# A change to a kernel

A Trainium2 kernel in Tile. Each change is traced through the code before it is run; then its result is given, and at the end why.

## The inputs

From the reference program:

~~~python
D_MODEL = 1024
BATCH = 1
SEQ = 1024
DEPTH = 1
HEAD_DIM = 64
ATTN_HEADS = D_MODEL // 2 // HEAD_DIM
RWKV_HEADS = D_MODEL // 2 // HEAD_DIM
ATTN_WIDTH = ATTN_HEADS * HEAD_DIM
RWKV_WIDTH = RWKV_HEADS * HEAD_DIM
ATTN_BRANCHES = ((128, 1), (512, 4), (2048, 16))
DECAY_LORA = 64
AAA_LORA = 64
GATE_LORA = 128
RWKV_PROJ = 3 * RWKV_WIDTH + DECAY_LORA + AAA_LORA + GATE_LORA
IN_PROJ = 3 * ATTN_WIDTH + RWKV_PROJ
D_FF = 4 * D_MODEL
NORM_EPS = 1e-6
GN_EPS = HEAD_DIM * 1e-5
NEG_INF = -1e30
kernel_name = 'hybrid_dilated_attn_rwkv7_encoder'
_first_inputs = setup_inputs
~~~

The reference program's inputs, by name, type and shape:

~~~text
x: float32 [1, 1024, 1024]
ln1_g: float32 [1, 1024]
w_in: float32 [1, 1024, 3328]
q_norm_g: float32 [1, 64]
k_norm_g: float32 [1, 64]
tshift_prev: float32 [1, 1792]
tshift_next: float32 [1, 1792]
rwkv_w0: float32 [1, 2, 512]
rwkv_w2: float32 [1, 2, 64, 512]
rwkv_a0: float32 [1, 2, 512]
rwkv_a2: float32 [1, 2, 64, 512]
rwkv_g2: float32 [1, 128, 512]
rwkv_k_k: float32 [1, 512]
rwkv_k_a: float32 [1, 512]
rwkv_r_k: float32 [1, 8, 64]
rwkv_gn_w: float32 [1, 512]
rwkv_gn_b: float32 [1, 512]
w_out: float32 [1, 1024, 1024]
ln2_g: float32 [1, 1024]
w_up: float32 [1, 1024, 4096]
w_down: float32 [1, 4096, 1024]
~~~

## The kernel

This version passes the check below. Parts that the changes do not touch are left out, as marked.

~~~python
import math
from contextlib import ExitStack, contextmanager
import concourse.bass as bass
import concourse.tile as tile
from concourse import mybir
from concourse._compat import with_exitstack
F32 = mybir.dt.float32
F32R = mybir.dt.float32r
AF = mybir.ActivationFunctionType
ALU = mybir.AluOpType
AX = mybir.AxisListType
PSUM = bass.MemoryType.PSUM
DRAM = bass.MemoryType.DRAM
P = 128
S = 1024
D = 1024
NK = 8
HD = 64
C = 64
NCH = 16
DECAY = math.exp(-0.5)
NORM_EPS = 1e-6
GN_EPS = HD * 1e-5
VEC = {}
_o = 0
for _n, _w in (("g1", 8), ("g2n", 8), ("sp", 14), ("sn", 14), ("a0f", 4), ("a0b", 4), ("kk", 4), ("ka", 4),
               ("rk", 4), ("gnw", 4), ("gnb", 4), ("qg", 1), ("kg", 1)):
    VEC[_n] = (_o, _w)
    _o += _w
NVEC = _o
CST = {}
_o = 0
for _n, _w in (("ident", 128), ("trif", 128), ("trib", 128), ("blk", 128), ("blk2", 2), ("one2", 2),
               ("id2", 64), ("gmf0", 128), ("gmf1", 128), ("gmb0", 128), ("gmb1", 128), ("nmf", 64), ("nmb", 64)):
    CST[_n] = (_o, _w)
    _o += _w
NCST = _o
NATT = 8 * 896 + 512
@with_exitstack
def tile_trunk(ctx: ExitStack, tc: tile.TileContext, xT, w_in, w_o, w_up, w_dn, vecs, w2w0, a2, g2, cst, att,
               outT, dbg=None):
    nc = tc.nc
    dbg = dbg or {}
    @contextmanager
    def ahead(n):
        p = tc.cur_priority
        tc.cur_priority = max(p - n, 0)
        start = tc.cur_priority
        yield
        tc.cur_priority = p + tc.cur_priority - start
    def r2f(ap):
        return ap.bitcast(F32)
    cp = ctx.enter_context(tc.tile_pool(name="cp", bufs=1))
    dr = ctx.enter_context(tc.tile_pool(name="dr", bufs=1, space=DRAM))
    vt = cp.tile([P, NVEC], F32, name="vt")
    nc.scalar.dma_start(vt, vecs)
    ct = cp.tile([P, NCST], F32, name="ct")
    nc.scalar.dma_start(ct, cst)
    def V(n, i=0):
        o, w = VEC[n]
        return vt[:, o + i:o + i + 1]
    def K(n):
        o, w = CST[n]
        return ct[:, o:o + w]
    ident = K("ident")
    qh_dr = [dr.tile([P, S], F32, name=f"qh_dr{p}") for p in range(4)]
    ql_dr = [dr.tile([P, S], F32, name=f"ql_dr{p}") for p in range(4)]
    kh_dr = [dr.tile([P, S], F32, name=f"kh_dr{p}") for p in range(4)]
    kl_dr = [dr.tile([P, S], F32, name=f"kl_dr{p}") for p in range(4)]
    v_dr = [dr.tile([2, S, 65], F32, name=f"v_dr{p}") for p in range(4)]
    rec_dr = [dr.tile([P, NCH, 4, 512], F32, name=f"rec_dr{d}") for d in range(2)]
    vt_dr = dr.tile([P, NCH, 4, 64], F32, name="vt_dr")
    bon_dr = dr.tile([P, 4, S], F32, name="bon_dr")
    g_dr = dr.tile([P, 4, S], F32, name="g_dr")
    cat_dr = [dr.tile([P, S], F32, name=f"cat_dr{i}") for i in range(4)]
    LC = cp.tile([P, 2, NCH, 4], F32, name="LC")
    H = [slice(0, 64), slice(64, 128)]
    c0 = cp.tile([P, 14], F32, name="c0")
    nc.vector.tensor_add(c0, vt[:, VEC["sp"][0]:VEC["sp"][0] + 14], vt[:, VEC["sn"][0]:VEC["sn"][0] + 14])
    nc.vector.tensor_scalar(c0, c0, -1.0, 1.0, ALU.mult, ALU.add)
    def split_w(raw, hi, lo):
        nc.scalar.copy(hi, raw)
        nc.vector.tensor_sub(lo, raw, r2f(hi))
    def mm3(ps, lh, ll, rh, rl, start, stop):
        nc.tensor.matmul(ps, lh, rh, start=start, stop=False)
        nc.tensor.matmul(ps, lh, rl, start=False, stop=False)
        nc.tensor.matmul(ps, ll, rh, start=False, stop=stop)
    def rsqrt_small(out, src, scale, eps_t):
        nc.scalar.activation(out, src, AF.Sqrt, bias=eps_t, scale=scale)
        nc.vector.reciprocal(out, out)
    eps = cp.tile([P, 4], F32, name="eps")
    for i, e in enumerate((NORM_EPS, 1e-12, GN_EPS)):
        nc.vector.memset(eps[:, i:i + 1], e)
    def v3(t):
        return t.rearrange("p (c x) -> p c x", x=64)
    def head_inv(sq, scale, e, sp, pp):
        pss = pp()
        for t in range(sq.shape[1] // P):
            nc.tensor.matmul(pss[:, 2 * t:2 * t + 2], sq[:, t * P:(t + 1) * P], K("blk2"), start=True, stop=True)
        n = sq.shape[1] // P * 2
        rn = sp.tile([P, n], F32, name="rn", tag="rn")
        nc.vector.tensor_scalar(rn, pss[:, 0:n], scale, e, ALU.mult, ALU.add)
        nc.vector.reciprocal(rn, rn)
        return rn
    def head_rep(rn, sp, pp):
        rx = sp.tile([P, 8, 64], F32, name="rx", tag="rx")
        nc.scalar.activation(rx, rn.rearrange("p (i o) -> p i o", o=1).to_broadcast([P, 8, 64]), AF.Sqrt)
        psb = pp()
        for t in range(4):
            nc.tensor.transpose(psb[:, t * P:(t + 1) * P], rx[:, 2 * t:2 * t + 2].rearrange("p h x -> p (h x)"), ident)
        return psb
    hv = cp.tile([P, 8], F32, name="hv")
    for i, n in enumerate(("a0f", "a0b")):
        o, w = VEC[n]
        nc.vector.tensor_scalar(hv[:, i * 4:i * 4 + 4], vt[:, o:o + 4], 0.5, None, ALU.mult)
    hka = cp.tile([P, 8], F32, name="hka")
    nc.vector.tensor_scalar(hka[:, 0:4], vt[:, VEC["ka"][0]:VEC["ka"][0] + 4], 0.5, None, ALU.mult)
    nc.vector.tensor_scalar(hka[:, 4:8], vt[:, VEC["ka"][0]:VEC["ka"][0] + 4], -0.5, 1.0, ALU.mult, ALU.add)
    qg8 = cp.tile([P, 1], F32, name="qg8")
    rstd = cp.tile([P, 16], F32, name="rstd")[:, 0:8]
    nc.vector.tensor_scalar(qg8, V("qg"), HD ** -0.5, None, ALU.mult)
    id2 = K("id2").rearrange("p (o x) -> p o x", o=1)
    def mats(t, h):
        return t.rearrange("(i b) x -> i (b x)", b=4)[:, 0:4096].rearrange("i (j t) -> j i t", t=64)[:, h * 8:h * 8 + 8]
    def diag(t):
        return t[:, 0:1024].rearrange("q (j x) -> q j x", x=64)[:, :, 0:16]
    def in_proj():
        with ExitStack() as st:
            st2 = st.enter_context(ExitStack())
            hp = st2.enter_context(tc.tile_pool(name="hp", bufs=1, reuse_waits="tile"))
            s1 = st.enter_context(ExitStack())
            pa = [st2.enter_context(tc.tile_pool(name="pa", bufs=3, space=PSUM, reuse_waits="tile"))]
            pq_ = [lambda: pa[0].tile([P, 512], F32, name="psq", tag="acc")]
            pm = s1.enter_context(tc.tile_pool(name="pm", bufs=2, side="right", space=PSUM, reuse_waits="tile"))
            pg = s1.enter_context(tc.tile_pool(name="pg", bufs=2, side="right", space=PSUM, reuse_waits="tile"))
            pd = s1.enter_context(tc.tile_pool(name="pd", bufs=1, side="right", space=PSUM, reuse_waits="tile"))
            def pp():
                return pm.tile([P, 512], F32, name="pse", tag="m")
            def pq():
                return pq_[0]()
            hh = [hp.tile([P, S], F32R, name=f"hh{k}") for k in range(NK)]
            hl = [hp.tile([P, S], F32R, name=f"hl{k}") for k in range(NK)]
            acc = hp.tile([P, S], F32, name="acc")
            wp = st2.enter_context(tc.tile_pool(name="wp", bufs=2, reuse_waits="tile"))
            order = [24, 16, 12, 20]
            plan = [[25,17,13,21],[18,14,22],[19,15,23],[0,4,8,1,5,2,6,3,7,9,10,11]]
            for q in plan:
                order += q
            raws = [None] * 3
            def prefetch():
                i = len(raws)
                if i < len(order):
                    r = []
                    for j in range(2):
                        raw = wp.tile([P, 4, P], F32, name="raw")
                        nc.sync.dma_start(raw, w_in[order[i]][:, 4 * j:4 * j + 4])
                        r.append(raw)
                    raws.append(r)
            early = [[pa[0].tile([P, 512], F32, name="ps_u", tag="acc") for _ in range(2)],
                     [pa[0].tile([P, 512], F32, name="ps_u", tag="acc"), pd.tile([P, 512], F32, name="ps_u", tag="psd")],
                     [pg.tile([P, 512], F32, name="ps_u", tag="psg") for _ in range(2)]]
            with tc.tile_pool(name="xp", bufs=2, side="right", reuse_waits="tile") as xp:
                wx = []
                def weights(i, q):
                    w = [xp.tile([P, NK, P], dt, name=n + str(i), bufs=1) for n, dt in (("wr", F32), ("wxh", F32R), ("wxl", F32R))]
                    for j in range(2):
                        ks = slice(4 * j, 4 * j + 4)
                        q.dma_start(w[0][:, ks], w_in[order[i]][:, ks])
                    wx.append(w)
                def products(i, k):
                    for hf in range(2):
                        sl = slice(hf * 512, (hf + 1) * 512)
                        mm3(early[i][hf], wx[i][1][:, k], wx[i][2][:, k], hh[k][:, sl], hl[k][:, sl], k == 0, k == NK - 1)
                weights(0, nc.gpsimd)
                for k in range(NK):
                    xt = xp.tile([P, S], F32, name="xt", bufs=3)
                    nc.sync.dma_start(xt, xT[k * P:(k + 1) * P, :])
                    if k in (2,4):
                        weights(len(wx), nc.sync)
                    sq = xp.tile([P, S], F32, name="sq")
                    nc.scalar.activation(hh[k], xt, AF.Copy, scale=V("g1", k))
                    nc.vector.scalar_tensor_tensor(hl[k], xt, V("g1", k), r2f(hh[k]), ALU.mult, ALU.subtract)
                    if k == 0:
                        nc.scalar.activation(acc, xt, AF.Square)
                    else:
                        nc.scalar.activation(sq, xt, AF.Square)
                        nc.vector.tensor_add(acc[:, 0:512], acc[:, 0:512], sq[:, 0:512])
                        nc.gpsimd.tensor_add(acc[:, 512:S], acc[:, 512:S], sq[:, 512:S])
                    for i, at in enumerate((0, 2, 4)):
                        if k == at:
                            for j in range(2):
                                ks = slice(4 * j, 4 * j + 4)
                                split_w(wx[i][0][:, ks], wx[i][1][:, ks], wx[i][2][:, ks])
                            for kk in range(k if i < 2 else 2):
                                products(i, kk)
                        if k >= at and i < 2:
                            products(i, k)
                zt = xp.tile([P, S], F32, name="zt", tag="sq")
                nc.gpsimd.memset(zt, 0.0)
                tdr = []
                for i in range(4):
                    td = dr.tile([64, 1040], F32, name=f"td{i}")
                    nc.scalar.dma_start(td[:, 0:1024], zt[0:64])
                    nc.scalar.dma_start(td[:, 1024:1040], zt[0:64, 0:16])
                    tdr.append(td)
                prefetch()
                psr = pp()
                for t in range(8):
                    nc.tensor.matmul(psr[:, 2 * t:2 * t + 2], acc[:, t * P:(t + 1) * P], K("one2"), start=True, stop=True)
                rsqrt_small(rstd, psr[:, 0:16].rearrange("p (t x) -> p t x", x=2)[:, :, 0], 1.0 / D, eps[:, 0:1])
                rep = acc
                for hf in range(2):
                    psb = pp()
                    for t in range(4):
                        nc.tensor.matmul(psb[:, t * P:(t + 1) * P], rstd[:, hf * 4 + t:hf * 4 + t + 1].to_broadcast([P, P]),
                                         ident, start=True, stop=True)
                    nc.vector.tensor_copy(rep[:, hf * 512:(hf + 1) * 512], psb)
                for k in range(2, NK):
                    products(2, k)
            tqs = [st2.enter_context(tc.tile_pool(name="tq", bufs=1, reuse_waits="tile"))]
            up = s1.enter_context(tc.tile_pool(name="up", bufs=1, side="right", reuse_waits="tile"))
            tw = up.tile([P, S], F32R, name="tw")
            xa = up.tile([P, S], F32R, name="xa")
            ones = up.tile([33, P], F32R, name="ones")
            w0s = up.tile([33, 2, P], F32R, name="w0s")
            nc.vector.tensor_scalar(ones, ident[0:33], 0.0, 1.0, ALU.mult, ALU.add)
            nc.vector.tensor_scalar(w0s.rearrange("p d c -> p (d c)"), ct[0:33, 0:2 * P], 0.0, None, ALU.mult)
            npr = [0]
            def proj(c, evac):
                i = npr[0]
                assert order[i] == c
                npr[0] += 1
                if i < 3:
                    for hf in range(2):
                        evac(hf, early[i][hf])
                    return
                ws = []
                for raw in raws[i]:
                    wh = wp.tile([P, 4, P], F32R, name="wh", bufs=4)
                    wl = wp.tile([P, 4, P], F32R, name="wl", bufs=4)
                    split_w(raw, wh, wl)
                    ws.append((wh, wl))
                prefetch()
                pss = []
                for hf in range(2):
                    sl = slice(hf * 512, (hf + 1) * 512)
                    ps = pa[0].tile([P, 512], F32, name="ps_u", tag="acc")
                    for k in range(NK):
                        wh, wl = ws[k // 4]
                        mm3(ps, wh[:, k % 4], wl[:, k % 4], hh[k][:, sl], hl[k][:, sl], k == 0, k == NK - 1)
                        if k % 2 == 1:
                            yield
                    evac(hf, ps)
            def u_tile(c):
                ur = up.tile([P, S + 2], F32, name="ur")
                nc.gpsimd.memset(ur[:, 0:1], 0.0)
                nc.gpsimd.memset(ur[:, S + 1:S + 2], 0.0)
                def evac(hf, ps):
                    nc.vector.tensor_mul(ur[:, 1 + hf * 512:1 + (hf + 1) * 512], ps, rep[:, hf * 512:(hf + 1) * 512])
                yield from proj(12 + c, evac)
                us = up.tile([P, S], F32, name="us", bufs=6)
                nc.scalar.activation(us, ur[:, 1:S + 1], AF.Copy, scale=c0[:, c:c + 1])
                nc.vector.scalar_tensor_tensor(us, ur[:, 0:S], V("sp", c), us, ALU.mult, ALU.add)
                nc.vector.scalar_tensor_tensor(us, ur[:, 2:S + 2], V("sn", c), us, ALU.mult, ALU.add)
                return us
            def qk_tile(p, which):
                def evac(hf, ps):
                    sl = slice(hf * 512, (hf + 1) * 512)
                    tq = tqs[hf % len(tqs)]
                    qc = tq.tile([P, 512], F32, name="qc")
                    nc.vector.tensor_mul(qc, ps, rep[:, sl])
                    sq = tq.tile([P, 512], F32, name="qsq", tag="qt")
# ... lines 273 to 276 left out
                    hi = tq.tile([P, 512], F32R, name="qhi", tag="qt")
                    nc.scalar.copy(hi, qc)
                    lo = tq.tile([P, 512], F32R, name="qlo")
# ... lines 280 to 283 left out
            def v_tile(p):
                def evac(hf, ps):
                    sl = slice(hf * 512, (hf + 1) * 512)
                    tq = tqs[hf % len(tqs)]
                    vc = tq.tile([P, 512], F32, name="vc", tag="qc")
# ... lines 289 to 292 left out
                    vn = tq.tile([P, 4, 2, 65], F32, name="vn", tag="qt")
# ... lines 294 to 298 left out
            def dense():
                for c in order:
                    if c >= 12:
                        T[c - 12] = yield from u_tile(c - 12)
                    elif c >= 8:
                        yield from v_tile(c - 8)
                    else:
                        yield from qk_tile(c % 4, c // 4)
                    T.setdefault(c - 12, None)
                    yield
                    if c == 25:
                        yield from gates()
            T = {}
            filler = dense()
            credit = [0.0]
            def until(c):
                while c not in T:
                    next(filler)
            def drive(g, rate):
                while True:
                    try:
                        with ahead(0):
                            next(g)
                    except StopIteration as e:
                        return e.value
                    credit[0] += rate
                    while credit[0] >= 1.0:
                        credit[0] -= 1.0
                        next(filler, None)
# ... lines 328 to 346 left out
            def gates():
# ... lines 348 to 350 left out
                for p in range(4):
                    g2t = up.tile([P, P], F32, name="g2t")
                    nc.sync.dma_start(g2t, g2[:, p * P:(p + 1) * P])
                    for hf in range(2):
# ... lines 355 to 357 left out
                        gt = tqs[0].tile([P, 512], F32, name="gt", tag="qc")
# ... lines 359 to 361 left out
            def per_half(w):
                p, hf, kr, vr = w["p"], w["hf"], w["kr"], w["vr"]
                sl = slice(hf * 512, hf * 512 + 512)
                sq = up.tile([P, 512], F32, name="sq", tag="tm")
                nc.scalar.activation(sq, kr[:, sl], AF.Square, scale=V("kk", p))
                rn = head_inv(sq, 1.0, 1e-12, up, pp)
                kkn = w["kkn"] = up.tile([P, 512], F32, name="kkn")
                nc.vector.scalar_tensor_tensor(kkn, kr[:, sl], V("kk", p), head_rep(rn, up, pp), ALU.mult, ALU.mult)
                yield
                VT = up.tile([P, 8, 64], F32, name="VT", tag="rx")
# ... lines 372 to 379 left out
                om = w["om"] = up.tile([P, 4, 2, P], F32, name="om")
# ... lines 381 to 391 left out
            def unit_a(u, w, d):
# ... lines 393 to 395 left out
                th = up.tile([P, 512], F32, name="th")
# ... lines 397 to 401 left out
                EE = up.tile([P, 8, 65], F32, name="EE")
                Ei = up.tile([P, 8, 64], F32, name="Ei")
# ... lines 404 to 415 left out
                al = up.tile([P, 8, 2, 64], F32, name="al")
                bk = up.tile([P, 8, 3, 64], F32, name="bk")
# ... lines 418 to 420 left out
                kt = up.tile([P, 512], F32, name="kt", bufs=2)
                nc.scalar.activation(kt, th, AF.Identity, bias=hka[:, 4 + p:5 + p], scale=hka[:, p:p + 1])
                tm = up.tile([P, 512], F32, name="tm", tag="tm")
# ... lines 424 to 433 left out
                gd = dr.tile([64, 1040], F32, name=f"gd{u}")
                Gs = []
                for h in range(2):
                    G = up.tile([P, 8, P], F32, name="G", bufs=2)
                    Gs.append(G)
                    gm = K(f"gm{'fb'[d]}{h}").rearrange("p (o x) -> p o x", o=1)
                    for g in range(2):
                        ps = pg.tile([P, 4, P], F32, name="psg")
# ... lines 442 to 448 left out
                bks = up.tile([P, 8, 2, 64], F32, name="bks")
# ... lines 450 to 453 left out
                for h in range(2):
                    ps = pg.tile([P, 8, 64], F32, name="psb", tag="psg")
# ... lines 456 to 459 left out
                BK = up.tile([P, 8, 2, 64], F32, name="BK", tag="bks")
# ... lines 461 to 463 left out
                MP = up.tile([64, 16, 16], F32, name="MP")
                nc.sync.dma_start(MP, diag(gd))
                Ab = up.tile([P, 8, 64], F32, name="Ab")
# ... lines 467 to 471 left out
                Tt = up.tile([64, 16, 16], F32, name="Tt")
                Tp = up.tile([64, 16, 16], F32, name="Tp")
                nc.gpsimd.memset(Tt, 0.0)
                nc.gpsimd.memset(Tt.rearrange("p a b -> p (a b)")[:, 0:256:17], 1.0)
                for s in range(1, 16):
                    t = s if d == 0 else 15 - s
                    rs = slice(0, s) if d == 0 else slice(16 - s, 16)
                    tmp = up.tile([64, 16, 16], F32, name="stmp")
# ... lines 480 to 483 left out
                t16 = up.tile([P, 8, 64], F32, name="t16")
                t16t = up.tile([P, 8, 64], F32, name="t16t", bufs=2)
# ... lines 486 to 490 left out
            def unit_c(v):
                d, Ab, t16, t16t = v["d"], v["Ab"], v["t16"], v["t16t"]
                def prod(L, R):
                    ps = v3(pd.tile([P, 512], F32, name="psd"))
                    for c in range(8):
                        for h in range(2):
                            nc.tensor.matmul(ps[H[h], c], L[H[h], c], R[H[h], c], start=True, stop=True)
                        if c % 4 == 3:
                            yield
                    return ps
                nmask = K("nmb" if d else "nmf").rearrange("p (o x) -> p o x", o=1).to_broadcast([P, 8, 64])
                Nb = up.tile([P, 8, 64], F32, name="Nb")
                ps = yield from prod(Ab, t16)
                nc.vector.tensor_mul(Nb, ps, nmask)
                Y = t16t
                for it in range(3):
                    ps = yield from prod(Nb, Y)
                    if it < 2:
                        Y = up.tile([P, 8, 64], F32, name="Yt", bufs=2)
                        nc.vector.tensor_add(Y, ps, t16t)
                    else:
                        TF = up.tile([P, 8, 64], F32, name="TF", tag="Yt", bufs=2)
                        nc.vector.scalar_tensor_tensor(TF, ps, -1.0, t16t, ALU.mult, ALU.subtract)
                nc.sync.dma_start(rec_dr[d][:, v["cs"], v["p"], 448:512], TF)
            def bonus(w):
                p, hf, rr, vr = w["p"], w["hf"], w["rr"], w["vr"]
                sl = slice(hf * 512, hf * 512 + 512)
                bo, k1 = w["kt"]
                nc.gpsimd.tensor_add(bo, bo, k1)
                nc.vector.scalar_tensor_tensor(bo, bo, V("rk", p), rr[:, sl], ALU.mult, ALU.mult)
                ps = pp()
                nc.tensor.matmul(ps, K("blk"), bo, start=True, stop=True)
                yield
                nc.vector.tensor_mul(vr[:, sl], ps, vr[:, sl])
                nc.sync.dma_start(bon_dr[:, p, sl], vr[:, sl])
# ... lines 526 to 534 left out
            for p in range(4):
# ... lines 536 to 538 left out
                wr = up.tile([P, 4, P], F32, name="wr", tag="tm")
# ... lines 540 to 542 left out
                wb = up.tile([33, 2, P], F32, name="wb")
                for z in range(2):
                    nc.sync.dma_start(wb[32 * z:32 * z + 1], w2w0[:, 64:65, ps_].rearrange("d k c -> k d c"))
                wh = up.tile([P, 4, P], F32R, name="wh2")
                wl = up.tile([64, 4, P], F32R, name="wl2")
                nc.scalar.copy(wh, wr)
                nc.vector.tensor_sub(wl, wr[0:64], r2f(wh[0:64]))
                wbh = up.tile([33, 2, P], F32R, name="wbh")
# ... lines 551 to 564 left out
    class Attention:
        def __init__(self, st):
            self.a1 = st.enter_context(tc.tile_pool(name="a1", bufs=1, reuse_waits="tile"))
            self.pA = st.enter_context(tc.tile_pool(name="pA", bufs=1, space=PSUM, reuse_waits="tile"))
            self.into = None
            self.mult = self.a1.tile([P, 512], F32, name="mult")
            nc.sync.dma_start(self.mult, att[:, 7168:7680])
        def ptile(self, shape, name, tag="s", bufs=2):
            return self.pA.tile(shape, F32, name=name, tag=tag, bufs=bufs)
        @staticmethod
        def load(a1, bufs, p, h):
            w = {}
            qh = w["qh"] = a1.tile([P, S + 64], F32R, name="qh", bufs=bufs)
            ql = w["ql"] = a1.tile([P, S + 64], F32R, name="ql", bufs=bufs)
            kk = w["kk"] = a1.tile([P, S + 128], F32R, name="kk", bufs=bufs)
# ... lines 580 to 583 left out
            vA = a1.tile([P, 8, 65], F32, name="vA", bufs=bufs)
            nc.sync.dma_start(vA, v_dr[p][h].rearrange("(t p) c -> p t c", p=P))
            vB = a1.tile([P, 8, 65], F32, name="vB", bufs=bufs)
# ... lines 587 to 591 left out
        def bias(self, i):
            t = self.a1.tile([P, 896], F32, name="bias", bufs=2)
            nc.sync.dma_start(t, att[:, i * 896:(i + 1) * 896])
            return t
        def head(self, h, w, bias, OA, OB):
# ... lines 597 to 605 left out
            def scores(blocks, O, js):
                ps = self.ptile([P, 2, 256], "ps_s")
                sb = a1.tile([P, 2, 256], F32, name="sb", bufs=2)
# ... lines 609 to 619 left out
            for g in range(4):
# ... lines 621 to 630 left out
                pts = a1.tile([P, 4, P], F32, name="pts", bufs=2)
# ... lines 632 to 643 left out
            for c in range(4):
# ... lines 645 to 650 left out
                pts = a1.tile([P, 2, 256], F32, name="ptsb", tag="pts", bufs=2)
# ... lines 652 to 659 left out
        def pieces(self, nxt):
            late = None
            bias = self.bias(0)
            for p in range(4):
                self.p = p
                OA = self.a1.tile([P, 8, 132], F32, name="OA", bufs=2)
                OB = self.a1.tile([P, 8, 132], F32, name="OB", bufs=2)
# ... lines 667 to 684 left out
        def exchange(self, p, OA, OB):
            obd = dr.tile([S, 132], F32, name=f"obd{p}")
            for i in range(2):
                (nc.gpsimd if p == 3 else nc.sync).dma_start(obd[i * 512:(i + 1) * 512].rearrange("(p c) f -> p c f", c=4),
                                  OB[:, i * 4:(i + 1) * 4, :])
            (nc.gpsimd if p == 3 else nc.sync).dma_start(OB[:, 0:7, :], obd[64:960].rearrange("(j p) f -> p j f", p=P))
            (nc.gpsimd if p == 3 else nc.sync).dma_start(OB[0:64, 7, :], obd[960:1024])
            (nc.gpsimd if p == 3 else nc.sync).dma_start(OB[64:128, 7, :], obd[0:64])
        def finish(self, p, OA, OB):
# ... lines 694 to 696 left out
            mt = a1.tile([P, 8, 2], F32, name="mt")
            wA = a1.tile([P, 8, 2], F32, name="wA")
            wB = a1.tile([P, 8, 2], F32, name="wB")
            dn = a1.tile([P, 8, 2], F32, name="dn")
# ... lines 701 to 711 left out
            def bc(t):
                return t.rearrange("p j (h o) -> p j h o", o=1).to_broadcast([P, 8, 2, 64])
            on = a1.tile([P, 8, 2, 64], F32, name="on")
# ... lines 715 to 717 left out
            for hf in range(2):
# ... lines 719 to 723 left out
                if hf == 1:
                    parts.append((slice(0, 64), slice(448, 512)))
                if p == 3:
                    fh, fl = self.into
                    for to, fr in parts:
                        nc.scalar.copy(fh[:, to], ps[:, fr])
                        nc.vector.tensor_sub(fl[:, to], ps[:, fr], r2f(fh[:, to]))
                    continue
                aT = a1.tile([P, 512], F32, name="aT")
                nc.scalar.copy(aT, ps)
                for to, fr in parts:
                    (nc.gpsimd if p == 3 else nc.sync).dma_start(cat_dr[p][:, to], aT[:, fr])
    def mixers(st, st2, filler, T, tqs, pq_):
        left = st.enter_context(ExitStack())
        right = st.enter_context(ExitStack())
        pa = right.enter_context(tc.tile_pool(name="pa2", bufs=1, side="right", space=PSUM, reuse_waits="tile"))
        def pbank():
            return pa.tile([P, 512], F32, name="psb_", tag="acc")
        rt = right.enter_context(tc.tile_pool(name="rt", bufs=1, side="right", reuse_waits="tile"))
        sc = right.enter_context(tc.tile_pool(name="sc", bufs=2, side="right", reuse_waits="tile"))
        pC = right.enter_context(tc.tile_pool(name="pC", bufs=1, side="right", space=PSUM, reuse_waits="tile"))
        y = rt.tile([P, 8, 4, P], F32, name="y")
        chunk = lambda d, s: s if d == 0 else NCH - 1 - s
        def load(d, s):
            c = chunk(d, s)
            t = dict(rec=sc.tile([P, 4, 512], F32, name=f"rec{d}"))
            nc.sync.dma_start(t["rec"], rec_dr[d][:, c])
            for n in ("pv", "uv"):
                t[n] = sc.tile([P, 4, P], F32, name=f"{n}{d}")
                for h in range(2):
                    nc.sync.dma_start(t[n][H[h], :, H[1 - h]], vt_dr[H[h], c])
            return t
        RH = [(r, h) for r in range(4) for h in range(2)]
        def step(d, s, w, wn, psY):
            rec, uv, pv = w["rec"], w["uv"], w["pv"]
            c = chunk(d, s)
            ps = pC.tile([P, 2, 4, 64], F32, name=f"psc{d}")
            for r, h in RH:
                nc.tensor.matmul(ps[H[h], 0, r], rec[:, r, h * P:h * P + 64], pv[:, r, H[h]], start=True, stop=True)
            B = rt.tile([P, 4, 64], F32, name=f"B{d}", bufs=2)
            nc.scalar.copy(B, ps[:, 0])
            if wn is not None:
                pl = rt.tile([P, 4, 64], F32, name=f"pl{d}")
                for h in range(2):
                    nc.gpsimd.tensor_mul(pl[H[h]], pv[H[h], :, H[h]], LC[H[h], d, c].rearrange("p (r o) -> p r o", o=1).to_broadcast([64, 4, 64]))
            for r, h in RH:
                nc.tensor.matmul(ps[H[h], 1, r], rec[H[h], r, 448:512], B[H[h], r], start=True, stop=True)
            nc.scalar.copy(uv[H[0], :, H[0]], ps[H[0], 1])
            nc.vector.tensor_copy(uv[H[1], :, H[1]], ps[H[1], 1])
            if wn is not None:
                for r, h in RH:
                    nc.tensor.matmul(ps[H[h], 0, r], rec[:, r, 256 + h * 64:320 + h * 64], uv[:, r, H[h]], start=True, stop=True)
                for h in range(2):
                    nc.vector.tensor_add(wn["pv"][H[h], :, H[h]], ps[H[h], 0], pl[H[h]])
            for r, h in RH:
                nc.tensor.matmul(psY[H[h], r], uv[:, r, H[h]], rec[:, r, h * P + 64:h * P + P], start=True, stop=False)
                nc.tensor.matmul(psY[H[h], r], pv[H[h], r, H[h]], rec[H[h], r, 384:448], start=False, stop=True)
        def post(b):
            sl = slice(b * P, b * P + P)
            gt = rt.tile([P, 4, P], F32, name="gt")
            bon = rt.tile([P, 4, P], F32, name="bon")
            nc.sync.dma_start(gt, g_dr[:, :, sl])
            nc.sync.dma_start(bon, bon_dr[:, :, sl])
            ysq = rt.tile([P, 512], F32, name="ysq", tag="rx")
            ym = y[:, b]
            yf = ym.rearrange("p r x -> p (r x)")
            ps = pbank()
            nc.tensor.matmul(ps, K("blk"), yf, start=True, stop=True)
            nc.vector.scalar_tensor_tensor(yf, ps, -1.0 / HD, yf, ALU.mult, ALU.add)
            nc.scalar.activation(ysq, yf, AF.Square)
            rn = head_inv(ysq, 1.0 / HD, GN_EPS, rt, pbank)
            ps = head_rep(rn, rt, pbank)
            for p in range(4):
                nc.vector.scalar_tensor_tensor(ym[:, p], ym[:, p], V("gnw", p), ps[:, p * P:p * P + P], ALU.mult, ALU.mult)
                nc.vector.scalar_tensor_tensor(ym[:, p], ym[:, p], V("gnb", p), bon[:, p], ALU.add, ALU.add)
            nc.gpsimd.tensor_mul(yf, yf, gt.rearrange("p r x -> p (r x)"))
            nc.scalar.copy(rw[0][:, :, sl], ym)
            nc.vector.tensor_sub(rw[1][:, :, sl], ym, r2f(rw[0][:, :, sl]))
        a0 = right.enter_context(tc.tile_pool(name="a0", bufs=1, side="right", reuse_waits="tile"))
        extra = ExitStack()
        tqs.append(extra.enter_context(tc.tile_pool(name="tq2", bufs=1, side="right", reuse_waits="tile")))
        pQ = extra.enter_context(tc.tile_pool(name="pQ", bufs=1, side="right", space=PSUM, reuse_waits="tile"))
        pq_[0] = lambda: pQ.tile([P, 512], F32, name="psq", tag="q")
        first, rw, att_ = [], [], []
        def dense_step():
            more = next(filler, 1) != 1
            if not first and all(c in T for c in (-12, -8, -4)):
                first.append(Attention.load(a0, 1, 0, 0))
            return more
        def attention():
            extra.close()
            st2.close()
            fp = st.enter_context(tc.tile_pool(name="fp", bufs=1, reuse_waits="tile"))
            rw.extend(fp.tile([P, 4, S], F32R, name=f"rw{i}") for i in range(2))
            att_.append(Attention(left))
            return att_[0].pieces(first[0])
        work = [filler, None]
        credit = [0.0]
        def fill(dense, pieces):
            credit[0] += 1.0
            while credit[0] > 0:
                if work[1] is None:
                    if dense_step():
                        credit[0] -= 1.0 / dense
                        continue
                    work[1] = attention()
                with ahead(200):
                    if next(work[1], 1) == 1:
                        break
                credit[0] -= 1.0 / pieces
        ld = [[load(d, s) for d in range(2)] for s in range(1)]
        for d in range(2):
            for h in range(2):
                nc.gpsimd.memset(ld[0][d]["pv"][H[h], :, H[h]], 0.0)
        for s in range(NCH):
            if s == NCH // 2 and work[1] is None:
                while dense_step():
                    pass
                work[1] = attention()
            if s + 1 < NCH:
                ld.append([load(d, s + 1) for d in range(2)])
            psY = pC.tile([P, 2, 4, 64], F32, name="psY")
            for d in range(2):
                with ahead(400):
                    step(d, s, ld[s][d], ld[s + 1][d] if s + 1 < NCH else None, psY[:, d])
            fill(20, 6)
            with ahead(400):
                for d in range(2):
                    c = chunk(d, s)
                    yv = y[:, c // 2, :, c % 2 * 64:c % 2 * 64 + 64]
                    if s < NCH // 2:
                        nc.scalar.copy(yv, psY[:, d])
                    else:
                        nc.vector.tensor_add(yv, yv, psY[:, d])
                if s >= NCH // 2 and s % 2 == 1:
                    for d in range(2):
                        post(chunk(d, s) // 2)
        right.close()
        tail(work[1], left, rw, att_[0])
    def tail(pieces, left, rw, at):
        with ExitStack() as st:
            x1p = st.enter_context(tc.tile_pool(name="x1p", bufs=1, side="right", reuse_waits="tile"))
            wp = st.enter_context(tc.tile_pool(name="wp3", bufs=4, side="right", reuse_waits="tile"))
            pa = st.enter_context(tc.tile_pool(name="pa3", bufs=4, side="right", space=PSUM, reuse_waits="tile"))
            x1p.tile([P, 504], F32, name="rest3")
            x1 = [x1p.tile([P, S], F32, name=f"x1_{k}") for k in range(NK)]
            fh, fl = ([x1p.tile([P, S], F32R, name=f"f{i}{k}") for k in range(4)] + [rw[i][:, p] for p in range(4)] for i in range(2))
            HS = [slice(0, 512), slice(512, 1024)]
            def wtile(src):
                n = src.shape[1]
                raw = wp.tile([P, n, P], F32, name="w3raw", bufs=4)
                nc.sync.dma_start(raw, src)
                wh = wp.tile([P, n, P], F32R, name="w3h")
                wl = wp.tile([P, n, P], F32R, name="w3l")
                split_w(raw, wh, wl)
                return wh, wl
            def acc():
                return pa.tile([P, 512], F32, name="ps3", tag="acc")
            def some(n):
                with ahead(0):
                    for _ in range(n):
                        next(pieces, None)
            def cat(k):
                for hf in range(2):
                    raw = wp.tile([P, 512], F32, name="catr", tag="w3raw", bufs=4)
                    nc.sync.dma_start(raw, cat_dr[k][:, HS[hf]])
                    split_w(raw, fh[k][:, HS[hf]], fl[k][:, HS[hf]])
            def w_out(ks, c):
                wh, wl = wtile(w_o[c][:, ks[0]:ks[-1] + 1])
                for hf in range(2):
                    ps = acc()
                    for i, k in enumerate(ks):
                        mm3(ps, wh[:, i], wl[:, i], fh[k][:, HS[hf]], fl[k][:, HS[hf]], i == 0, i == len(ks) - 1)
                    nc.vector.tensor_add(x1[c][:, HS[hf]], x1[c][:, HS[hf]], ps)
            at.into = fh[3], fl[3]
            for c in range(NK):
                nc.sync.dma_start(x1[c], xT[c * P:(c + 1) * P, :])
                w_out([4, 5, 6, 7], c)
                some(4)
            some(1000)
            for k in range(3):
                cat(k)
            for c in range(NK):
                w_out([0,1], c)
            left.close()
            hp = st.enter_context(tc.tile_pool(name="hp3", bufs=1, reuse_waits="tile"))
            tp = st.enter_context(tc.tile_pool(name="tp3", bufs=4, reuse_waits="tile"))
            pm = st.enter_context(tc.tile_pool(name="pm3", bufs=1, space=PSUM, reuse_waits="tile"))
            hh = [hp.tile([P, S], F32R, name=f"h2h{k}") for k in range(NK)]
            hl = [hp.tile([P, S], F32R, name=f"h2l{k}") for k in range(NK)]
            sq = hp.tile([P, S], F32, name="sq3")
            for c in range(NK):
                w_out([2,3], c)
                nc.scalar.activation(hh[c], x1[c], AF.Copy, scale=V("g2n", c))
                nc.vector.scalar_tensor_tensor(hl[c], x1[c], V("g2n", c), r2f(hh[c]), ALU.mult, ALU.subtract)
                if c == 0:
                    nc.scalar.activation(sq, x1[c], AF.Square)
                else:
                    for hf in range(2):
                        t = tp.tile([P, 512], F32, name="sqt", tag="relu")
                        nc.scalar.activation(t, x1[c][:, HS[hf]], AF.Square)
                        nc.gpsimd.tensor_add(sq[:, HS[hf]], sq[:, HS[hf]], t)
            rep = hp.tile([P, S], F32, name="rep3")
            def scales():
                psr = pm.tile([P, 16], F32, name="psr3")
                for t in range(8):
                    nc.tensor.matmul(psr[:, 2 * t:2 * t + 2], sq[:, t * P:(t + 1) * P], K("one2"), start=True, stop=True)
                rstd = hp.tile([P, 8], F32, name="rstd3")
                rsqrt_small(rstd, psr.rearrange("p (t x) -> p t x", x=2)[:, :, 0], 1.0 / D, eps[:, 0:1])
                for hf in range(2):
                    psb = pm.tile([P, 512], F32, name="psb3")
                    for t in range(4):
                        nc.tensor.matmul(psb[:, t * P:(t + 1) * P], rstd[:, hf * 4 + t:hf * 4 + t + 1].to_broadcast([P, P]),
                                         ident, start=True, stop=True)
                    nc.vector.tensor_copy(rep[:, HS[hf]], psb)
            def two(src):
                return [wtile(src[:, 4 * j:4 * j + 4]) for j in range(2)]
            def full(ps, ws, rh, rl, hf):
                for k in range(NK):
                    wh, wl = ws[k // 4]
                    mm3(ps, wh[:, k % 4], wl[:, k % 4], rh[k][:, HS[hf]], rl[k][:, HS[hf]], k == 0, k == NK - 1)
            for g in range(4):
                for f in range(8):
                    ws = two(w_up[g * 8 + f])
                    pss = []
                    for hf in range(2):
                        ps = acc()
                        full(ps, ws, hh, hl, hf)
                        pss.append(ps)
                    if g + f == 0:
                        scales()
                    for hf in range(2):
                        t = tp.tile([P, 512], F32, name="relu")
                        nc.vector.scalar_tensor_tensor(t, pss[hf], 0.0, rep[:, HS[hf]], ALU.max, ALU.mult)
                        nc.gpsimd.tensor_mul(t, t, t)
                        nc.scalar.copy(fh[f][:, HS[hf]], t)
                        nc.vector.tensor_sub(fl[f][:, HS[hf]], t, r2f(fh[f][:, HS[hf]]))
                for c in range(NK):
                    ws = two(w_dn[g, c])
                    for hf in range(2):
                        ps = acc()
                        full(ps, ws, fh, fl, hf)
                        nc.vector.tensor_add(x1[c][:, HS[hf]], x1[c][:, HS[hf]], ps)
                        if g == 3:
                            nc.sync.dma_start(outT[c * P:(c + 1) * P, HS[hf]], x1[c][:, HS[hf]])
    in_proj()
_INS = ['xT', 'w_in', 'w_o', 'w_up', 'w_dn', 'vecs', 'w2w0', 'a2', 'g2', 'cst', 'att']
def _constants():
    import numpy as np
    f = np.float32
    i = np.arange(128)
    cc = i // 64
    same = cc[:, None] == cc[None, :]
    cst = np.zeros((128, NCST), f)
    def put(n, a):
        o, w = CST[n]
        cst[:, o:o + w] = a
    put("ident", np.eye(128))
    put("id2", np.concatenate([np.eye(64), np.eye(64)], 0))
    put("trif", same & (i[:, None] <= i[None, :]))
    put("trib", same & (i[:, None] >= i[None, :]))
    put("blk", same)
    put("blk2", cc[:, None] == np.arange(2)[None, :])
    put("one2", 1.0)
    t = np.arange(64)
    for d, n in ((0, "f"), (1, "b")):
        lt = (t[:, None] < t[None, :]) if d == 0 else (t[:, None] > t[None, :])
        le = lt | (t[:, None] == t[None, :])
        ab = np.concatenate([-lt.astype(f), le.astype(f)], 1)
        ak = np.concatenate([lt.astype(f), le.astype(f)], 1)
        put(f"gm{n}0", np.concatenate([ab, ak], 0))
        put(f"gm{n}1", np.concatenate([ak, ab], 0))
        blk = t // 16
        m = (blk[:, None] > blk[None, :]) if d == 0 else (blk[:, None] < blk[None, :])
        put(f"nm{n}", np.concatenate([m, m], 0))
    att = np.zeros((128, NATT), f)
    big = f(1e33)
    pp = i[:, None]
    d1 = np.abs(np.arange(256)[None, :] - 64 - pp)
    base = np.zeros((128, 896), f)
    base[:, 0:256] = np.where(d1 <= 64, d1, big)
    d2 = np.abs(np.arange(128)[None, :] - np.where(pp < 64, pp + 64, pp - 64))
    base[:, 256:384] = np.where(d2 <= 64, d2, big)
    for b in range(2):
        dl = np.abs(np.arange(256)[None, :] - 128 * b - pp)
        base[:, 384 + 256 * b:640 + 256 * b] = np.where((dl <= 64) | (dl % 4 == 0), 4 * dl, big)
        dk = np.abs(np.arange(256)[None, :] - 128 * b - pp)
        att[:, 7168 + 256 * b:7424 + 256 * b] = (dk <= 64).astype(f) + (dk % 4 == 0)
    for h in range(8):
        att[:, 896 * h:896 * h + 896] = base * f(-2.0 ** -(h + 1))
    return cst, att
def _layout(inputs):
    import numpy as np
    a = {k: np.asarray(v) for k, v in inputs.items()}
    ca = np.ascontiguousarray
    w_in = a["w_in"][0]
    r = {}
    r["xT"] = ca(a["x"][0].T)
    r["w_in"] = ca(w_in.reshape(8, 128, 26, 128).transpose(2, 1, 0, 3))
    r["w_o"] = ca(a["w_out"][0].reshape(8, 128, 8, 128).transpose(2, 1, 0, 3))
    r["w_up"] = ca(a["w_up"][0].reshape(8, 128, 32, 128).transpose(2, 1, 0, 3))
    r["w_dn"] = ca(a["w_down"][0].reshape(4, 8, 128, 8, 128).transpose(0, 3, 2, 1, 4))
    cols = lambda v: v.reshape(-1, 128).T
    two = lambda v: np.concatenate([v, v]).reshape(128, 1)
    r["vecs"] = ca(np.concatenate([
        cols(a["ln1_g"][0]), cols(a["ln2_g"][0]), cols(a["tshift_prev"][0]), cols(a["tshift_next"][0]),
        cols(a["rwkv_a0"][0, 0]), cols(a["rwkv_a0"][0, 1]), cols(a["rwkv_k_k"][0]), cols(a["rwkv_k_a"][0]),
        cols(a["rwkv_r_k"][0].reshape(-1)), cols(a["rwkv_gn_w"][0]), cols(a["rwkv_gn_b"][0]),
        two(a["q_norm_g"][0]), two(a["k_norm_g"][0])], axis=1))
    r["w2w0"] = ca(np.concatenate([a["rwkv_w2"][0], a["rwkv_w0"][0][:, None, :]], axis=1))
    r["a2"] = ca(a["rwkv_a2"][0])
    r["g2"] = ca(a["rwkv_g2"][0])
    r["cst"], r["att"] = _constants()
    return r
def kernel(**inputs):
    import numpy as _np
    import concourse.bacc as _bacc
    import concourse.tile as _tile
    from concourse import mybir as _mybir
    from concourse.bass_utils import run_bass_kernel_spmd as _run
    lay = _layout(inputs)
    nc = _bacc.Bacc("TRN2", target_bir_lowering=False, num_devices=1)
    arrays, args = {}, []
    for name in _INS:
        arrays[f"in_{name}"] = lay[name]
        args.append(nc.dram_tensor(f"in_{name}", lay[name].shape, _mybir.dt.from_np(lay[name].dtype),
                                   kind="ExternalInput").ap())
    args.append(nc.dram_tensor("out_0", (1024, 1024), F32, kind="ExternalOutput").ap())
    with _tile.TileContext(nc, schedule_with_timeline_sim=True) as tc:
        tile_trunk(tc, *args)
    r = _run(nc, [arrays], core_ids=[0])
    return _np.ascontiguousarray(r.results[0]["out_0"].T)[None]
~~~

## The check

Each version is built for the chip and then run in the instruction-level simulator with its race detector on. The run must end, and the outputs must be finite and agree with the reference within bounds. A version can fail by a data race, a semaphore race, a deadlock, NaN or inf, wrong values, a read of memory that it has not written, or a refusal by the build. The simulator fills memory that was never written with NaN and refuses most reads of bytes that still belong to an earlier tile. Tile gives a tile its slot at its first write; tiles of one tag take their slots in the order in which the code first writes them, while other ready work may be reordered; a deadlock over slots is found when the kernel is built. The race detector takes semaphore waits and drains, with what follows from them, as order. Queue order serves between TensorE's matmuls and transposes, except in the row-tile case below; on another engine it does not order a compute instruction's write after an earlier compute instruction's read, whatever the distance. It also counts as data races, when nothing orders them, two engines on one PSUM bank and 32-partition quadrant, reads included; two matmuls from different row tiles of one tiling mode into one bank and quadrant; and two Pool instructions in which different Q7 cores both read or both write the same 16 partitions, the cores being counted from each operand's start partition. A wait on an engine's compute instruction covers its earlier compute instructions. Most reads of SBUF or PSUM bytes last written under another tensor's name are refused, padding included.

## Change 1, to the kernel above

~~~diff
--- before.py
+++ after.py
@@ -117,7 +117,8 @@
     nc.vector.tensor_scalar(hka[:, 0:4], vt[:, VEC["ka"][0]:VEC["ka"][0] + 4], 0.5, None, ALU.mult)
     nc.vector.tensor_scalar(hka[:, 4:8], vt[:, VEC["ka"][0]:VEC["ka"][0] + 4], -0.5, 1.0, ALU.mult, ALU.add)
     qg8 = cp.tile([P, 1], F32, name="qg8")
-    rstd = cp.tile([P, 16], F32, name="rstd")[:, 0:8]
+    rst = cp.tile([P, 24], F32, name="rstd")
+    rstd = rst[:, 0:8]
     nc.vector.tensor_scalar(qg8, V("qg"), HD ** -0.5, None, ALU.mult)
     id2 = K("id2").rearrange("p (o x) -> p o x", o=1)
     def mats(t, h):
@@ -865,9 +866,9 @@
             x1p = st.enter_context(tc.tile_pool(name="x1p", bufs=1, side="right", reuse_waits="tile"))
             wp = st.enter_context(tc.tile_pool(name="wp3", bufs=4, side="right", reuse_waits="tile"))
             pa = st.enter_context(tc.tile_pool(name="pa3", bufs=4, side="right", space=PSUM, reuse_waits="tile"))
-            x1p.tile([P, 504], F32, name="rest3")
             x1 = [x1p.tile([P, S], F32, name=f"x1_{k}") for k in range(NK)]
             fh, fl = ([x1p.tile([P, S], F32R, name=f"f{i}{k}") for k in range(4)] + [rw[i][:, p] for p in range(4)] for i in range(2))
+            x1p.tile([P, 504], F32, name="rest3")
             HS = [slice(0, 512), slice(512, 1024)]
             def wtile(src):
                 n = src.shape[1]
@@ -928,7 +929,7 @@
                 psr = pm.tile([P, 16], F32, name="psr3")
                 for t in range(8):
                     nc.tensor.matmul(psr[:, 2 * t:2 * t + 2], sq[:, t * P:(t + 1) * P], K("one2"), start=True, stop=True)
-                rstd = hp.tile([P, 8], F32, name="rstd3")
+                rstd = rst[:, 8:16]
                 rsqrt_small(rstd, psr.rearrange("p (t x) -> p t x", x=2)[:, :, 0], 1.0 / D, eps[:, 0:1])
                 for hf in range(2):
                     psb = pm.tile([P, 512], F32, name="psb3")
~~~

### Trace

1. Hunks in order.
 - Hunk 1: the `cp` tile named `rstd` goes from [128,16] to [128,24] fp32 (64 to 96 bytes per partition). The handle becomes `rst`, and `rstd` is still columns 0:8.
 - Hunk 2: the unused [128,504] tile `rest3` (2016 bytes) moves behind the eight `x1_k` and eight `f{i}{k}` tiles in `x1p`.
 - Hunk 3: in `scales()`, the [128,8] tile `rstd3` of `hp3` gives way to `rst[:, 8:16]`.
 - No PSUM tag, matmul or DMA line is edited.

2. Hunk 1, names. `rst` is bound in `tile_trunk` before `def tail`, and `scales` is nested in `tail`, so the closure finds it. In `in_proj`, `rsqrt_small(rstd, ...)` writes columns 0..7 as before, and `rstd[:, hf * 4 + t:hf * 4 + t + 1]` reads columns 0..3 for hf=0 and 4..7 for hf=1. Columns 16:24 have no printed reader. Nothing unwritten is read here.

3. Hunk 3, writer before reader. Does anything read columns 8..15 before they hold data?
 - `nc.scalar.activation(out, src, AF.Sqrt, bias=eps_t, scale=scale)` writes all eight columns from `psr`, and `nc.vector.reciprocal(out, out)` rewrites them.
 - The matmuls then read 8+0..8+3 for hf=0 and 8+4..8+7 for hf=1, each through `.to_broadcast([P, P])`, the form already used on the first slice.
 - The bytes are written under the name `rstd`, the same tensor that is read.
 - Shapes agree: `psr.rearrange("p (t x) -> p t x", x=2)[:, :, 0]` is [128,8], and the output is [128,8].

4. Hunk 3, ordering. ScalarE writes, VectorE updates, TensorE reads. All three touch a tile's access pattern, so Tile records the read-after-write edges and emits the semaphores. The early readers use columns 0..7 and the late writer 8..15, so even without an edge their bytes are disjoint. Lifetime: `cp` is entered on `ctx` and lives to the end of the trunk, longer than `hp3`. `scales()` runs once, at `if g + f == 0`, so there is no second write of columns 8..15 against an earlier read.

5. Engine legality. The activation reads PSUM and writes fp32 SBUF at byte offset 32 in the tile, a multiple of 4, as the Trainium skill's SBUF page asks of operand starts. The matmul takes its stationary operand as a step-0 fp32 read of one column, unchanged in kind.

6. Hunk 2, addresses. `rest3` has no writer and no reader. Moving it shifts the `x1` and `f` tiles by 2016 bytes inside the right region, so they now overlie other bytes of the old tiles of `rt` and `sc`. Could one read stale bytes?
 - `nc.sync.dma_start(x1[c], xT[...])` fills all 1024 columns before `w_out([4, 5, 6, 7], c)` adds into them.
 - `cat(k)` for k = 0, 1, 2 fills both halves of `fh[k]`, `fl[k]` before `w_out([0,1], c)`.
 - `fh[3]`, `fl[3]` are written in `finish` for p == 3, partly left out and not edited, no later than `some(1000)`.
 - Later, `fh[f]` is written for all f before `full(ps, ws, fh, fl, hf)`.

7. Hunk 2, waits. The old right tiles belong to pools closed by `right.close()` before `tail`. Their accessors are traced earlier, so an `x1` or `f` first write waits only on earlier instructions. A wait backwards in program order makes no slot cycle. The shift may change when a DMA starts, not its result.

8. Space, tail after `left.close()`, in bytes per partition.
 - `cp` printed before: 320+4896+512+64+32+32+32+32+64 = 5984; after: 6016.
 - `fp` 32768; `tp3` 8192; `x1p` 2016+65536 = 67552; `wp3` 24576.
 - `hp3` before 65536+4096+4096+32 = 73760; after 73728.
 - Before: 5984+32768+8192+67552+24576+73760 = 212832. After: 6016+32768+8192+67552+24576+73728 = 212832.
 - Against 208 KiB = 212992 both leave 160. The 32 bytes cancel.

9. Space elsewhere, where 32 bytes are a net gain.
 - Mixers with the dense filler: left 6016+69632+20480+8256 = 104384; right 28704 (`rt`) + 49152 (`sc`) + 17472 (`a0`) + 8256 (`tq2`) = 103584; about 207968, with 5024 spare.
 - `in_proj` with `up`: the printed `up` tiles make 106592, giving 210976 and 2016 spare, but tiles in left-out lines of that phase cannot be counted. The total cannot be formed, and growth of 32 bytes against it is slight.

10. Weighing. No operand, order or lifetime fault was found. The riskiest new access is the matmul read of `rst[:, 8:16]`, closed by `rsqrt_small(rstd, psr...)`, which writes all eight columns under the same tensor name in a pool that never closes earlier. The residual risk is a build refusal if `in_proj` is full to within 32 bytes, which no printed line shows. The forecast is that the version passes.

Verdict before the run: it passes the check (chance of passing: 91 in 100).

### Result

The version passed the check. It also gave the right result on a Trainium2 chip.

## Why change 1 passed

A near version was refused by the build:

~~~text
ValueError: Not enough space for pool "tp3" with 8 kb per partition, max_allocated=0 in MemoryType.SB. There was 7.96875 kb per partition left
  Pool allocated at kernel.py:910
  line 1053, in kernel: tile_trunk(tc, *args)
~~~

From that version to this one:

~~~diff
--- before.py
+++ after.py
@@ -118,5 +118,6 @@
     nc.vector.tensor_scalar(hka[:, 4:8], vt[:, VEC["ka"][0]:VEC["ka"][0] + 4], -0.5, 1.0, ALU.mult, ALU.add)
     qg8 = cp.tile([P, 1], F32, name="qg8")
-    rstd = cp.tile([P, 24], F32, name="rstd")[:, 0:8]
+    rst = cp.tile([P, 24], F32, name="rstd")
+    rstd = rst[:, 0:8]
     nc.vector.tensor_scalar(qg8, V("qg"), HD ** -0.5, None, ALU.mult)
     id2 = K("id2").rearrange("p (o x) -> p o x", o=1)
@@ -929,5 +930,5 @@
                 for t in range(8):
                     nc.tensor.matmul(psr[:, 2 * t:2 * t + 2], sq[:, t * P:(t + 1) * P], K("one2"), start=True, stop=True)
-                rstd = hp.tile([P, 8], F32, name="rstd3")
+                rstd = rst[:, 8:16]
                 rsqrt_small(rstd, psr.rearrange("p (t x) -> p t x", x=2)[:, :, 0], 1.0 / D, eps[:, 0:1])
                 for hf in range(2):
~~~

The place where this could most easily break is SBUF space in `tail`, when `tp3` is allocated. Hunk 1 widens the `cp` tile named `rstd` from 64 to 96 bytes per partition, a growth of 32 that lasts to the end of the trunk. `rstd = rst[:, 8:16]` inside `scales()` pays it back: `hp3` no longer holds `rstd3`, whose 8 fp32 columns took 32 bytes.

The near version had the 24-column tile but kept `rstd = hp.tile([P, 8], F32, name="rstd3")`. Its build stopped at pool "tp3", which needs 8 kb where 7.96875 kb, or 8160 bytes, was left: exactly 32 short. The two differing places are the widened tile's handle and the `rstd3` line, so the refusal ties to them. With `rstd3` gone the shortfall is 0 and `tp3` just fits. The rule, that a pool must fit in what remains, comes from the message.

The new access is sound by the code: `rsqrt_small` writes all eight columns under the name `rstd` before the matmuls read them, `cp` outlives `scales()`, and `in_proj` uses only columns 0 to 7. The moved `rest3` has no accessor, and the printed lines write each `x1` and `f` tile before it is read, except that `fh[3]` and `fl[3]` are filled in `finish`, which is partly left out.

The trace in hindsight. The forecast was right. Step 8 decided it: "The 32 bytes cancel." Its margin is false: "both leave 160". By the message the near version lacked 32 bytes, so this version leaves 0; the same printed sums put the room at 212832 bytes, not 212992. The message does not show where the other 160 go. Step 9's spares of 5024 and 2016 rest on the same limit and become about 4864 and 1856; its `tq` and `tq2` sizes also rest on left-out lines. Step 10 placed the residual risk in `in_proj`, where those sums show about 1.8 KB; the tight point was `tp3` in `tail`. The pass settles the space doubt, and step 6's partly left-out `finish` caused no failure.

To carry over. When a long-lived tile grows in a kernel whose pools nearly fill SBUF, add up every phase it lives through and check that an equal number of bytes is freed in the fullest one. Treat a nominal limit such as 208 KiB as approximate when the margin is a few hundred bytes.
